# A change to a kernel

A Trainium2 kernel in Tile for eight cores. Each change is traced through the code before it is run; then its result is given, and at the end why.

## The inputs

From the reference program:

~~~python
D_MODEL = 1024
BATCH = 1
SEQ = 1024
DEPTH = 1
DEC_BATCH = 1
DEC_SEQ = 1024
PAST_LEN = 128
HEAD_DIM = 64
A_GROUPS = ((128, 1), (512, 4), (2048, 16))
A_HEADS_PER_GROUP = 4
A_HEADS = A_HEADS_PER_GROUP * len(A_GROUPS)
A_WIDTH = A_HEADS * HEAD_DIM
A_OUT = A_HEADS_PER_GROUP * HEAD_DIM
A_QBLOCK = 64
B_HEADS = 8
B_WIDTH = B_HEADS * HEAD_DIM
GRID_W = 64
NA_ROWS = 8
NA_COLS = 16
NA_QROWS = 8
NA_QCOLS = 16
ROPE_THETA = 500000.0
ROPE_DIMS = HEAD_DIM // 4
D_FF = 4 * D_MODEL
IN_COLS = 3 * A_WIDTH + 3 * B_WIDTH + 2 * D_MODEL
LN_EPS = 1e-5
DEEPNORM_ALPHA = (2.0 * DEPTH) ** 0.25
DEEPNORM_BETA = (8.0 * DEPTH) ** -0.25
NEG_INF = -1e30
kernel_name = "hybrid_dilated_neighbourhood_encoder"
_drawn_inputs = setup_float32
def setup_float32(seed: int = 0) -> dict:
    key = jax.random.key(0)
    ks = jax.random.split(key, 16)
    def nrm(k, shape, scale):
        return jax.random.normal(k, shape, jnp.float32) * scale
    return {
        'x_prompt': nrm(ks[0], (BATCH, SEQ, D_MODEL), 1.0),
        'x_sample': nrm(ks[1], (DEC_BATCH, DEC_SEQ, D_MODEL), 1.0),
        'w_in': nrm(ks[2], (DEPTH, D_MODEL, IN_COLS), D_MODEL ** -0.5),
        'b_gate': nrm(ks[3], (DEPTH, 2, D_MODEL), 0.1),
        'w_branch_a': nrm(ks[4], (DEPTH, A_OUT, D_MODEL), A_OUT ** -0.5),
        'w_branch_b': nrm(ks[5], (DEPTH, B_WIDTH, D_MODEL), B_WIDTH ** -0.5),
        'w_out': nrm(ks[6], (DEPTH, D_MODEL, D_MODEL), DEEPNORM_BETA * D_MODEL ** -0.5),
        'rel_pos_bias': nrm(ks[7], (DEPTH, B_HEADS, 2 * NA_ROWS - 1, 2 * NA_COLS - 1), 0.1),
        'ln1_g': 1.0 + nrm(ks[8], (DEPTH, D_MODEL), 0.02),
        'ln1_b': nrm(ks[9], (DEPTH, D_MODEL), 0.02),
        'w_ff1': nrm(ks[10], (DEPTH, D_MODEL, D_FF), D_MODEL ** -0.5),
        'b_ff1': nrm(ks[11], (DEPTH, D_FF), 0.02),
        'w_ff2': nrm(ks[12], (DEPTH, D_FF, D_MODEL), DEEPNORM_BETA * D_FF ** -0.5),
        'b_ff2': nrm(ks[13], (DEPTH, D_MODEL), 0.02),
        'ln2_g': 1.0 + nrm(ks[14], (DEPTH, D_MODEL), 0.02),
        'ln2_b': nrm(ks[15], (DEPTH, D_MODEL), 0.02),
    }
def setup_float32(seed=0):
    import zlib
    import numpy as np
    out = dict(_drawn_inputs(seed))
    spreads = {}
    factors = {'b_gate': 25.655,
     'rel_pos_bias': 8.0,
     'ln1_g': 7.681,
     'ln1_b': 7.326,
     'b_ff1': 19.572,
     'b_ff2': 120.487,
     'ln2_g': 24.19,
     'ln2_b': 23.892}
    for name, (base, spread) in spreads.items():
        noise = np.random.default_rng([zlib.crc32(name.encode()), seed]).standard_normal(out[name].shape)
        drawn = base * np.exp(spread * noise) if base else spread * noise
        out[name] = jnp.asarray(drawn.astype(out[name].dtype))
    for name, factor in factors.items():
        out[name] = (out[name] * factor).astype(out[name].dtype)
    return out
def setup_inputs():
    return {k: jnp.asarray(v).astype(jnp.bfloat16) for k, v in setup_float32(0).items()}
~~~

## The kernel

This version passes the check below.

~~~python
import numpy as np
import concourse.bass as bass
from concourse import mybir
from concourse.kernels.custom_comms.operand import get_peer_info
from concourse.libnrt import PhysicalAddress, logical_to_physical_core_id
BF = mybir.dt.bfloat16
F32 = mybir.dt.float32
ACT = mybir.ActivationFunctionType
ALU = mybir.AluOpType
NEG = -1e30
ALPHA = 2.0 ** 0.25
EPS = 1e-5
RG = [list(range(8))]
PW = 48
FA = 102
def input_shard_spec():
    return {}
def _np_bf16(a):
    import ml_dtypes
    return np.ascontiguousarray(np.asarray(a, dtype=np.float32).astype(ml_dtypes.bfloat16))
CCOLS = [(0, 23), (8, 31), (24, 31), (40, 24)]
CLO = [8, 0, 0, 0]
def _consts():
    half = 8
    inv = 500000.0 ** (-np.arange(half, dtype=np.float64) / half)
    ang = np.arange(1024, dtype=np.float64)[None, :] * inv[:, None]
    C = np.concatenate([np.cos(ang), np.cos(ang)], 0)
    S = np.concatenate([-np.sin(ang), np.sin(ang)], 0)
    rope = np.concatenate([C, S], 1)
    ident = np.eye(128)
    p = np.arange(128)[:, None]
    kk = np.arange(256)[None, :]
    m0 = np.where(np.abs(kk - 64 - p) <= 64, 0, NEG)
    m1a = np.where(np.abs(kk - p) <= 64, 0, NEG)
    m1b = np.where(np.abs(kk - 128 - p) <= 64, 0, NEG)
    k1 = np.arange(128)[None, :]
    m2 = np.where((k1 % 2) == (p % 2), 0, NEG)
    small = np.concatenate([ident, m0, m1a, m1b, m2, ident[::-1]], 1)
    mb = []
    for Rr in range(2):
        for Cc in range(4):
            r = 8 * Rr + p // 16
            c = 16 * Cc + p % 16
            c0, n = CCOLS[Cc]
            kr = (4 * Rr + np.arange(12))[None, :, None]
            kc = (c0 + np.arange(n))[None, None, :]
            wr = np.clip(r - 4, 0, 8)[:, :, None]
            wc = np.clip(c - 8, 0, 48)[:, :, None]
            ok = (kr >= wr) & (kr < wr + 8) & (kc >= wc) & (kc < wc + 16)
            mb.append(np.where(ok, 0, NEG).reshape(128, -1))
    maskb = np.concatenate(mb, 1)
    return _np_bf16(rope), _np_bf16(small), _np_bf16(maskb)
def kernel(tc, ins, outs):
    nc = tc.nc
    rope_c, small_c, maskb_c = _consts()
    rope_d = nc.inline_tensor(rope_c, name="rope_c")
    small_d = nc.inline_tensor(small_c, name="small_c")
    maskb_d = nc.inline_tensor(maskb_c, name="maskb_c")
    TB = maskb_c.shape[1]
    win = ins["w_in"][0].rearrange("(k p) f -> p k f", p=128)
    stgA = nc.dram_tensor("stgA", [1024, FA], F32)
    stgB = nc.dram_tensor("stgB", [1024, 128], BF)
    vbd = nc.dram_tensor("vbd", [1024, 192], BF)
    rpbd = nc.dram_tensor("rpbd", [2, 24 * PW], BF)
    from contextlib import ExitStack
    es = ExitStack()
    with es:
        P = es.enter_context(tc.tile_pool(name="persist", bufs=1))
        PS = es.enter_context(tc.tile_pool(name="ps", bufs=1, space=bass.MemoryType.PSUM))
        def ps_mm(shape, dt=F32):
            return PS.tile(shape, dt, tag="mm", name="mm", bufs=3)
        def ps_s(shape, dt=F32):
            return PS.tile(shape, dt, tag="s", name="s", bufs=2)
        def ps_t(shape, dt=BF):
            return PS.tile(shape, dt, tag="t", name="t", bufs=3)
        def ps_v(shape, dt=F32):
            return PS.tile(shape, dt, tag="t", name="t", bufs=3)
        small = P.tile([128, 1152], BF, name="small")
        xown = P.tile([128, 2, 1024], BF, name="xown")
        vecs = P.tile([128, 64], F32, name="vecs")
        hb = P.tile([128, 16], F32, name="hb")
        halfc = P.tile([128, 1], F32, name="halfc")
        nc.gpsimd.memset(halfc[:], -0.5)
        x1T = P.tile([128, 8, 256], BF, name="x1T")
        ident = small[:, 0:128]
        m0 = small[:, 128:384]
        m1 = [small[:, 384:640], small[:, 640:896]]
        m2 = small[:, 896:1024]
        J = small[:, 1024:1152]
        M = es.enter_context(tc.tile_pool(name="mid", bufs=1))
        KB = 1024
        wout = M.tile([128, 8, 1024], BF, name="wout", offset=0)
        mergedT = M.tile([128, 8, 256], BF, name="mergedT", offset=16 * KB)
        wbr = M.tile([128, 6, 1024], BF, name="wbr", offset=20 * KB)
        attnT = M.tile([128, 6, 256], BF, name="attnT", offset=32 * KB)
        sg = M.tile([128, 8, 512], BF, name="sg", offset=35 * KB)
        E = ExitStack()
        EP = E.enter_context(tc.tile_pool(name="early", bufs=1))
        WX = E.enter_context(tc.tile_pool(name="wgx", bufs=1))
        E1 = ExitStack()
        EA = E1.enter_context(tc.tile_pool(name="early1", bufs=1, side="right"))
        xT = EA.tile([128, 8, 1024], BF, name="xT")
        wqkv = EA.tile([128, 8, 960], BF, name="wqkv")
        rope = EA.tile([128, 2048], BF, name="rope")
        maskb = EA.tile([128, TB], BF, name="maskb")
        Eb = EA.tile([128, 2, 16 * PW], BF, name="Eb")
        Er = EA.tile([128, 2, 16 * PW], BF, name="Er")
        rp = EA.tile([2, 24, PW], BF, name="rp")
        vBn = EA.tile([128, 8, 192], BF, name="vBn")
        xoT = EP.tile([128, 8, 256], BF, name="xoT")
        Tb = EP.tile([128, 2, TB], BF, name="Tb")
        vecr = EP.tile([64, 128], BF, name="vecr")
        q01 = EP.tile([128, 1024], BF, name="q01")
        kz = [EP.tile([128, 1024], BF, tag=f"u{g}", name=f"kz{g}", bufs=1) for g in range(2)]
        q2 = EP.tile([128, 1024], BF, name="q2")
        k2 = EP.tile([128, 1024], BF, name="k2")
        qB = EP.tile([128, 1024], BF, name="qB")
        kBz = [EP.tile([128, 1024], BF, name=f"kBz{h}") for h in range(2)]
        nc.gpsimd.memset(kz[0][64:128, :], 0.0)
        nc.gpsimd.memset(kz[1][0:64, :], 0.0)
        nc.gpsimd.memset(q2[64:128, :], 0.0)
        nc.gpsimd.memset(k2[64:128, :], 0.0)
        nc.gpsimd.memset(kBz[0][64:128, :], 0.0)
        nc.gpsimd.memset(kBz[1][0:64, :], 0.0)
        vg0 = EP.tile([128, 9, 64], BF, name="vg0")
        vg1 = EP.tile([128, 8, 64], BF, name="vg1")
        vg2 = EP.tile([128, 8, 64], BF, name="vg2")
        vB = [EP.tile([128, 128], BF, name=f"vB{i}") for i in range(16)]
        oA = [EP.tile([128, 8, 34], F32, name=f"oA{g}") for g in range(3)]
        oB = EP.tile([128, 8, 128], BF, name="oB")
        got = {}
        def et(shape, dt, tag, bufs=2):
            return EP.tile(shape, dt, tag=tag, name=tag, bufs=bufs)
        es.enter_context(tc.manual_schedule(engines={mybir.EngineType.SP, mybir.EngineType.PE, mybir.EngineType.DVE, mybir.EngineType.Activation}))
        warm = EP.tile([128, 512], BF, name="warm")
        nc.vector.memset(warm[:], 0.0)
        pws = [ps_s([128, 512]) for _ in range(2)]
        for n in range(13):
            nc.tensor.matmul(pws[n > 6][:], warm[:, 0:128], warm[:], start=True, stop=True)
        woken = EP.tile([128, 1], F32, name="woken")
        nc.vector.memset(rp[:], 0.0)
        nc.vector.memset(rope[:, 0:1024], 1.0)
        nc.vector.memset(rope[:, 1024:2048], 0.0)
        pid = nc.partition_id()
        j = pid % 4
        nc.gpsimd.dma_start(rp[:, 4:19, 8:39], ins["rel_pos_bias"][0, bass.ds(j * 2, 2), :, :])
        nc.gpsimd.dma_start(rpbd[:, :], rp[:].rearrange("h a b -> h (a b)"))
        def ldx(*bounds):
            with tc.If(pid < 4) as br:
                for lo, hi in zip(bounds, bounds[1:]):
                    nc.sync.dma_start_transpose(out=xT[:, :, lo:hi], in_=ins["x_prompt"][0, lo:hi, :])
            with br.Else():
                for lo, hi in zip(bounds, bounds[1:]):
                    nc.sync.dma_start_transpose(out=xT[:, :, lo:hi], in_=ins["x_sample"][0, lo:hi, :])
        def ldq(a, off, n, step, w, eng=nc.sync):
            for i in range(n):
                eng.dma_start(wqkv[:, :, a + i * w:a + (i + 1) * w], win[:, :, bass.ds(j * w + off + i * step, w)])
        if True:
            ldq(0, 0, 2, 256, 64)
            nc.scalar.copy(woken[:], pws[0][:, 0:1])
            ldq(128, 768, 2, 256, 64, nc.scalar)
            ldx(0, 256)
            ldx(256, 384, 512)
            ldq(256, 512, 2, 768, 64)
            for p0 in (0, 64):
                nc.sync.dma_start(rope[p0:p0 + 16, :], rope_d[:, :])
            ldq(768, 2048, 1, 256, 64)
            ldq(832, 3328, 1, 512, 128)
            ldx(512, 768, 1024)
            ldq(640, 1536, 1, 256, 64)
            nc.sync.dma_start(small[:], small_d[:, :])
            ldq(704, 1792, 1, 256, 64)
            ldq(384, 2304, 2, 512, 128)
            for s, nm in enumerate(("x_prompt", "x_sample")):
                nc.sync.dma_start_transpose(out=xoT[:, :, s * 128:(s + 1) * 128], in_=ins[nm][0, bass.ds(pid * 128, 128), :])
            nc.sync.dma_start(xown[:, 0, :], ins["x_prompt"][0, bass.ds(pid * 128, 128), :])
            nc.sync.dma_start(xown[:, 1, :], ins["x_sample"][0, bass.ds(pid * 128, 128), :])
            nc.sync.dma_start(vecr[0:16, :], ins["b_gate"][0].rearrange("g (k p) -> (g k) p", p=128))
            nc.sync.dma_start(vecr[16:24, :], ins["ln1_g"][0].rearrange("(k p) -> k p", p=128))
            nc.sync.dma_start(vecr[24:32, :], ins["ln1_b"][0].rearrange("(k p) -> k p", p=128))
            nc.sync.dma_start(vecr[32:64, :], ins["b_ff1"][0].rearrange("(k p) -> k p", p=128))
            nc.sync.dma_start(maskb[:], maskb_d[:, :])
            for h in range(2):
                src = bass.AP(rpbd, h * 24 * PW, [[PW, 8], [1, 16], [1, 16 * PW]])
                nc.sync.dma_start(Er[:, h, :], src)
            wg = [WX.tile([128, 2048], BF, name=f"wg{k}", offset=k * 4 * KB) for k in range(8)]
            def ldg(*ks):
                for k in ks:
                    nc.sync.dma_start(wg[k][:], win[:, k, 3840:5888])
            ldg(0)
        def proj1(hf, jobs, parts=((0, 512),)):
            pss = [ps_mm([128, 512]) for _ in jobs]
            for c, (lo, w) in enumerate(parts):
                for ps, (a, evac) in zip(pss, jobs):
                    for k in range(8):
                        nc.tensor.matmul(ps[:, lo:lo + w], wqkv[:, k, a:a + 128], xT[:, k, hf * 512 + lo:hf * 512 + lo + w],
                                         start=(k == 0), stop=(k == 7))
                        if k == 4:
                            flush()
                    if c == len(parts) - 1:
                        evac(ps, hf)
        pend = []
        filling = []
        exchanged = []
        def flush():
            while pend:
                pend.pop(0)[1]()
        SWAP = list(range(8, 16)) + list(range(8)) + list(range(16, 32))
        def rope_evac(dsts):
            def f(ps, hf):
                sl = slice(hf * 512, (hf + 1) * 512)
                raw = EA.tile([128, 512], BF, tag="raw", name="raw", bufs=2)
                nc.scalar.copy(raw[:], ps[:])
                rot = EA.tile([128, 512], BF, tag="t2", name="t2", bufs=1)
                t1 = EA.tile([128, 512], BF, tag="t1", name="t1", bufs=2)
                def both():
                    nc.vector.tensor_mul(rot[:], rot[:], rope[:, 1024 + hf * 512:1024 + (hf + 1) * 512])
                def put(p0, n, dst, d0):
                    nc.vector.tensor_add(dst[d0:d0 + n, sl], t1[p0:p0 + n, :], rot[p0:p0 + n, :])
                e1 = nc.vector if filling else nc.gpsimd
                work = [lambda: nc.vector.stream_shuffle(rot[:], raw[:], SWAP),
                        lambda: e1.tensor_mul(t1[:], raw[:], rope[:, hf * 512:(hf + 1) * 512]), both]
                work += [lambda d=d: put(*d) for d in dsts]
                for i, w in enumerate(work):
                    pend.append([-2 * i, w])
            return f
        def kB_evac(ps, hf):
            hs = slice(hf * 512, (hf + 1) * 512)
            nc.scalar.copy(kBz[0][0:64, hs], ps[0:64, :])
            nc.scalar.copy(kBz[1][64:128, hs], ps[64:128, :])
        ev01 = [(0, rope_evac([(0, 128, q01, 0)])), (128, rope_evac([(0, 64, kz[0], 0), (64, 64, kz[1], 64)])),
                (256, rope_evac([(0, 64, q2, 0), (64, 64, k2, 0)]))]
        def vB_part(groups):
            for t2 in groups:
                psv = ps_mm([128, 2, 192])
                for t in range(2):
                    for k in range(8):
                        nc.tensor.matmul(psv[:, t, :], xT[:, k, (t2 * 2 + t) * 128:(t2 * 2 + t + 1) * 128],
                                         wqkv[:, k, 768:960], start=(k == 0), stop=(k == 7))
                        if k % 4 == 3:
                            yield 400
                (nc.vector.tensor_copy if filling else nc.scalar.copy)(vBn[:, t2 * 2:t2 * 2 + 2, :], psv[:])
        proj1(0, ev01[0:2], ((0, 256), (256, 128), (384, 128)))
        proj1(0, ev01[2:3])
        for n, _ in enumerate(vB_part((0, 1))):
            if n == 2:
                flush()
        proj1(1, ev01[0:1], ((0, 256), (256, 256)))
        proj1(1, ev01[1:2])
        def vchunk(ps_ap, lhs, a, n):
            for k in range(8):
                nc.tensor.matmul(ps_ap, lhs(k), wqkv[:, k, a:a + n], start=(k == 0), stop=(k == 7))
        psv = ps_mm([128, 8, 64])
        for i in range(1, 8):
            o = 64 + 128 * (i - 1)
            vchunk(psv[:, i, :], lambda k: xT[:, k, o:o + 128], 640, 64)
            if i == 4:
                flush()
        nc.scalar.copy(vg0[:, 1:8, :], psv[:, 1:8, :])
        psv = ps_mm([64, 2, 64])
        for i, o in ((0, 0), (1, 960)):
            vchunk(psv[:, i, :], lambda k: xT[:, k, o:o + 64], 640, 64)
        nc.scalar.copy(vg0[0:64, 0:9:8, :], psv[:])
        filling.append(True)
        def f_v(dst, view, a):
            psv = ps_mm([128, 8, 64])
            for i in range(8):
                for k in range(8):
                    nc.tensor.matmul(psv[:, i, :], view(i, k), wqkv[:, k, a:a + 64], start=(k == 0), stop=(k == 7))
                    if k % 4 == 3:
                        yield 140
            nc.vector.tensor_copy(dst[:], psv[:])
        def f_proj(a, evac, side=None, hfs=(0, 1)):
            for hf in hfs:
                ps = ps_mm([128, 512])
                for k in range(8):
                    nc.tensor.matmul(ps[:], wqkv[:, k, a:a + 128], xT[:, k, hf * 512:(hf + 1) * 512],
                                     start=(k == 0), stop=(k == 7))
                    yield 263
                    if side is not None and k % 4 == 3:
                        next(side, None)
                        yield 200
                evac(ps, hf)
        def q_evac(ps, hf):
            for Cc in range(4):
                nc.scalar.copy(qB[:, (hf * 4 + Cc) * 128:(hf * 4 + Cc + 1) * 128].rearrange("p (r c) -> p r c", c=16),
                               ps[:].rearrange("p (r c) -> p r c", c=64)[:, :, 16 * Cc:16 * Cc + 16])
        def f_vB():
            yield from vB_part((2, 3))
            nc.sync.dma_start(vbd[:, :].rearrange("(t p) f -> p t f", p=128), vBn[:])
            ldg(1, 2)
            nc.sync.dma_start(vg2[:], vbd[:, 0:64].rearrange("(m r) f -> m r f", r=8))
            ldg(3, 4)
            for half in range(4):
                for Cc in range(4):
                    c0, n = CCOLS[Cc]
                    eng = nc.sync if Cc % 2 else nc.gpsimd
                    eng.dma_start(vB[half * 4 + Cc][0:4 * n, :],
                                      vbd[:, :].rearrange("(r c) f -> r c f", c=64)[4 * half:4 * half + 4, c0:c0 + n, 64:192])
            ldg(5, 6, 7)
            nc.sync.dma_start(wbr[:, 0:2, :], ins["w_branch_a"][0].rearrange("(k p) f -> p k f", p=128))
            nc.sync.dma_start(wbr[:, 2:6, :], ins["w_branch_b"][0].rearrange("(k p) f -> p k f", p=128))
        offs = {}
        off = 0
        for Rr in range(2):
            for Cc in range(4):
                offs[(Rr, Cc)] = off
                off += 12 * CCOLS[Cc][1]
        def f_bias():
            for h in range(2):
                for q in range(2):
                    ps = ps_mm([128, 8 * PW])
                    nc.tensor.matmul(ps[:], J, Er[:, h, q * 8 * PW:(q + 1) * 8 * PW], start=True, stop=True)
                    nc.scalar.mul(Eb[:, h, q * 8 * PW:(q + 1) * 8 * PW], ps[:], 8.0)
                    yield
            for Rr in range(2):
                for Cc in range(4):
                    c0, n = CCOLS[Cc]
                    off = offs[(Rr, Cc)]
                    for h in range(2):
                        ev = Eb[:, h, :].rearrange("p (a b) -> p a b", b=PW)
                        ev = ev[:, 4 - 4 * Rr:16 - 4 * Rr, CLO[Cc]:CLO[Cc] + n]
                        nc.gpsimd.tensor_add(Tb[:, h, off:off + 12 * n].rearrange("p (a b) -> p a b", b=n), ev,
                                             maskb[:, off:off + 12 * n].rearrange("p (a b) -> p a b", b=n))
        tg = [EP.tile([128, 8, 64], BF, name=f"tg{g}") for g in range(3)]
        def combine():
            rA = got["A"]
            st = rA[:].bitcast(BF).rearrange("p r (g f) -> p r g f", f=68)
            stf = rA[:].rearrange("p r (g f) -> p r g f", f=34)
            cf = EP.tile([128, 8, 3], F32, name="cf")
            mm_ = EP.tile([128, 8], F32, name="mmx")
            nc.vector.tensor_copy(cf[:], stf[:, :, :, 32])
            nc.vector.tensor_reduce(mm_[:], cf[:], mybir.AxisListType.X, ALU.min)
            nc.vector.tensor_sub(cf[:], mm_[:].unsqueeze(2).to_broadcast([128, 8, 3]), cf[:])
            nc.scalar.activation(cf[:], cf[:], ACT.Exp)
            dn = EP.tile([128, 8, 3], F32, name="dn")
            nc.vector.tensor_mul(dn[:], cf[:], stf[:, :, :, 33])
            ds_ = EP.tile([128, 8], F32, name="ds_")
            nc.vector.tensor_reduce(ds_[:], dn[:], mybir.AxisListType.X, ALU.add)
            nc.vector.reciprocal(ds_[:], ds_[:])
            nc.vector.tensor_mul(cf[:], cf[:], ds_[:].unsqueeze(2).to_broadcast([128, 8, 3]))
            for g in range(3):
                nc.vector.tensor_mul(tg[g][:], st[:, :, g, 0:64], cf[:, :, g].unsqueeze(2).to_broadcast([128, 8, 64]))
            nc.vector.tensor_add(tg[0][:], tg[0][:], tg[1][:])
            nc.vector.tensor_add(tg[0][:], tg[0][:], tg[2][:])
        def transposes_A():
            for s in range(2):
                pt = ps_s([128, 2, 128], BF)
                for k in range(2):
                    nc.tensor.transpose(pt[:, k, :], tg[0][:, 4 * s + 2 * k:4 * s + 2 * k + 2, :].rearrange("p a b -> p (a b)"), ident)
                nc.scalar.copy(attnT[:, 0:2, s * 128:(s + 1) * 128], pt[:])
        def transposes_B():
            rB = got["B"]
            for s in range(2):
                pt = ps_t([128, 4, 128], BF)
                for k in range(4):
                    got["trB"] = nc.tensor.transpose(pt[:, k, :], rB[:, 4 * s + k, :], ident).ins.name
                nc.vector.tensor_copy(attnT[:, 2:6, s * 128:(s + 1) * 128], pt[:])
        def f_xo():
            pvv = ps_t([128, 64], BF)
            nc.tensor.transpose(pvv[:], vecr[:], ident[0:64, 0:64])
            nc.vector.tensor_copy(vecs[:], pvv[:])
            nc.vector.tensor_scalar(hb[:], vecs[:, 0:16], 0.5, None, ALU.mult)
            yield 70
        def f_gates():
            for f in range(8):
                if f == 7:
                    transposes_A()
                ps = ps_mm([128, 512])
                th = et([128, 512], BF, "thm", 2)
                for g in range(2):
                    if f == 7 and g == 1:
                        assert exchanged
                        transposes_B()
                    for k in range(8):
                        nc.tensor.matmul(ps[:, g * 256:(g + 1) * 256], wg[k][:, g * 1024 + f * 128:g * 1024 + (f + 1) * 128],
                                         xoT[:, k, :], start=(k == 0), stop=(k == 7))
                        if k % 2 == 1:
                            yield 270
                def tanh(f=f, ps=ps, th=th):
                    for g in range(2):
                        nc.scalar.activation(th[:, g * 256:(g + 1) * 256], ps[:, g * 256:(g + 1) * 256], ACT.Tanh,
                                             bias=hb[:, g * 8 + f:g * 8 + f + 1], scale=0.5)
                pend.append([1, tanh])
                pend.append([-8, lambda f=f, th=th: nc.vector.tensor_scalar(sg[:, f, :], th[:], 0.5, 0.5, ALU.mult, ALU.add)])
                if f == 4:
                    combine()
        bias = f_bias()
        fillers = [
            ("vB", f_vB()),
            ("vg1", f_v(vg1, lambda i, k: xT[:, k, :].rearrange("p (s r) -> p r s", r=4)[:, i // 2, 128 * (i % 2):128 * (i % 2) + 128], 704)),
            ("qk2", f_proj(256, ev01[2][1], None, (1,))),
            ("xo", f_xo()),
            ("qB", f_proj(384, q_evac, bias)),
            ("kB", f_proj(512, kB_evac, bias)),
            ("gates", f_gates()),
        ]
        done = set()
        seen = set()
        credit = [0.0]
        def step():
            name, gen = fillers[0]
            try:
                c = next(gen)
                for p in pend:
                    p[0] += 1
                for p in [p for p in pend if p[0] > 3]:
                    pend.remove(p)
                    p[1]()
                return c
            except StopIteration:
                done.add(name)
                fillers.pop(0)
                return 0
        def fill(ns):
            credit[0] += ns
            while fillers and credit[0] > 0:
                credit[0] -= step()
        def require(*names):
            if all(n in seen for n in names):
                return
            seen.update(names)
            while not all(n in done for n in names):
                step()
            flush()
        def block(q, k, mask, nk, chunks, fin, den, alt=False):
            c = {}
            def s1():
                ps = ps_s([128, nk])
                nc.tensor.matmul(ps[:], q(), k(), start=True, stop=True)
                st = ps
                negm = et([128, 1], F32, "negm", 4)[:, 0:1] if den is None else den[0]
                nc.vector.tensor_tensor_reduce(out=st[:, 0:nk], in0=ps[:], in1=mask, scale=-0.125, scalar=3e38,
                                               op0=ALU.add, op1=ALU.min, accum_out=negm)
                pb = et([128, 384], BF, "pb", 3)
                d = et([128, 1], F32, "den", 4)[:, 0:1] if den is None else den[1]
                nc.scalar.activation(pb[:, 0:nk], st[:, 0:nk], ACT.Exp, scale=-1.0, bias=negm, accum_out=d)
                c["pb"], c["d"] = pb, d
            def s2():
                pb = c["pb"]
                pt = ps_t([128, 3, 128], BF)
                ptb = et([128, 3, 128], BF, "ptb", 3)
                cpy = nc.scalar.copy if alt else nc.vector.tensor_copy
                o = 0
                for ci, (n, v) in enumerate(chunks):
                    nc.tensor.transpose(pt[0:n, ci, :], pb[:, o:o + n], ident)
                    o += n
                if all(ch[0] == chunks[0][0] for ch in chunks):
                    n = chunks[0][0]
                    cpy(ptb[0:n, 0:len(chunks), :], pt[0:n, 0:len(chunks), :])
                else:
                    for ci, (n, v) in enumerate(chunks):
                        cpy(ptb[0:n, ci, :], pt[0:n, ci, :])
                c["ptb"] = ptb
            def s3():
                pv = ps_v([128, 64])
                for ci, (n, v) in enumerate(chunks):
                    nc.tensor.matmul(pv[:], c["ptb"][0:n, ci, :], v, start=(ci == 0), stop=(ci == len(chunks) - 1))
                fin(pv, c["d"])
            return s1, s2, s3
        def finA(g, i):
            def f(pv, d):
                nc.scalar.copy(oA[g][:, i, 0:32].bitcast(BF), pv[:])
                if i == 7:
                    if g == 0:
                        nc.gpsimd.dma_start(stAv[0].rearrange("(b p) f -> p b f", p=128), oA[0][:])
                    elif g == 1:
                        for h in range(2):
                            nc.sync.dma_start(stAv[1][512 * h:512 * h + 512, :].rearrange("(p r) f -> p r f", r=4),
                                                oA[1][:].rearrange("p (r h) f -> p h r f", h=2)[:, h])
                    else:
                        nc.sync.dma_start(stAv[2].rearrange("(p i) f -> p i f", i=8), oA[2][:])
                        exchange_A()
            return f
        def exchange_A():
            rA = got["A"] = EP.tile([128, 8, FA], F32, tag="u0", name="rA", bufs=1)
            with tc.collective(replica_groups=RG, shared_outs=[rA[:]], sems=1) as cc:
                (recv,) = cc.sems
                inc = cc.remote_dma_broadcast_einops(rA[:], stgA[:, :], remote_sem=recv, rearrange="R (S p) f -> S p R f")
                cc.wait_inc(recv, inc, acquire=[rA[:]])
        def stA(g, i):
            return (oA[g][:, i, 32:33], oA[g][:, i, 33:34])
        def finB(i, h):
            def f(pv, d):
                rc = et([128, 1], F32, "rc", 4)
                nc.vector.reciprocal(rc[:], d)
                if h == 0:
                    nc.scalar.mul(oB[:, i, 0:64], pv[:], rc[:, 0:1])
                else:
                    nc.vector.tensor_scalar(oB[:, i, 64:128], pv[:], rc[:, 0:1], None, ALU.mult)
                if h == 1:
                    Rr, Cc = i // 4, i % 4
                    dst = stgB[:, :].rearrange("(r c) f -> r c f", c=64)[8 * Rr:8 * Rr + 8, 16 * Cc:16 * Cc + 16, :]
                    nc.sync.dma_start(dst, oB[:, i, :])
            return f
        stAv = [stgA[:, g * 34:(g + 1) * 34] for g in range(3)]
        q1v = q01[:].rearrange("p (s r) -> p r s", r=4)
        k1v = kz[1][:].rearrange("p (s r) -> p r s", r=4)
        q2v = q2[:].rearrange("p (m r) -> p r m", r=8)
        k2v = k2[:].rearrange("p (m r) -> p r m", r=8)
        qBv = qB[:].rearrange("p (b q) -> p b q", q=128)
        kBv = [kBz[h][:].rearrange("p (r c) -> p r c", c=64) for h in range(2)]
        jobs = []
        for i in range(8):
            lo, hi = max(0, 128 * i - 64), min(1024, 128 * i + 192)
            ch = [(64 if c in (0, 8) else 128, vg0[0:64 if c in (0, 8) else 128, c, :]) for c in (i, i + 1)]
            mo = lo - (128 * i - 64)
            jobs.append(((), block(lambda i=i: q01[:, 128 * i:128 * i + 128], lambda lo=lo, hi=hi: kz[0][:, lo:hi],
                                   m0[:, mo:mo + hi - lo], hi - lo, ch, finA(0, i), stA(0, i)), 670))
        for i in range(8):
            r, h = i // 2, i % 2
            jobs.append((("vg1",) if i < 7 else ("vg1", "qk2"), block(lambda r=r, h=h: q1v[:, r, 128 * h:128 * h + 128], lambda r=r: k1v[:, r, :], m1[h], 256,
                                         [(128, vg1[:, 2 * r, :]), (128, vg1[:, 2 * r + 1, :])], finA(1, i), stA(1, i)), 670))
        for i in range(8):
            jobs.append((("vB", "qk2"), block(lambda i=i: q2v[:, i, :], lambda i=i: k2v[:, i, :], m2, 128,
                                               [(128, vg2[:, i, :])], finA(2, i), stA(2, i)), 670))
        for Rr in range(2):
            for Cc in range(4):
                c0, n = CCOLS[Cc]
                i = Rr * 4 + Cc
                for h in range(2):
                    o = offs[(Rr, Cc)]
                    ch = [(4 * n, vB[(Rr + a) * 4 + Cc][0:4 * n, 64 * h:64 * h + 64]) for a in range(3)]
                    jobs.append((("vB", "qB", "kB", "xo"),
                                 block(lambda h=h, i=i: qBv[:, i, :],
                                       lambda h=h, Rr=Rr, c0=c0, n=n: kBv[h][:, 4 * Rr:4 * Rr + 12, c0:c0 + n],
                                       Tb[:, h, o:o + 12 * n], 12 * n, ch, finB(i, h), None, alt=False), 430))
        def ldf(k, h, eng):
            return eng.dma_start(wff1[k][:, h * 2048:(h + 1) * 2048], ins["w_ff1"][0, k * 128:(k + 1) * 128, h * 2048:(h + 1) * 2048])
        e1_open = True
        N = len(jobs)
        for i in range(N + 3):
            w = jobs[min(i, N - 1)][2]
            if i < N:
                require(*jobs[i][0])
                if i >= 24 and e1_open:
                    e1_open = False
                    for _ in range(4):
                        step()
                    E1.close()
                    F1C = ExitStack()
                    F1 = F1C.enter_context(tc.tile_pool(name="ff1", bufs=1, side="right", reuse_waits="tile"))
                    wff1 = [F1.tile([128, 4096], BF, name=f"wff1_{k}") for k in range(8)]
                if i in (31, 34):
                    h = slice(0, 4) if i == 31 else slice(4, 8)
                    nc.scalar.dma_start(wout[:, h, :], ins["w_out"][0].rearrange("(k p) f -> p k f", p=128)[:, h, :])
                jobs[i][1][0]()
            fill(w / 2)
            if 0 <= i - 2 < N:
                jobs[i - 2][1][1]()
            fill(w / 2)
            if 0 <= i - 3 < N:
                jobs[i - 3][1][2]()
        rB = got["B"] = EP.tile([128, 8, 128], BF, tag="u1", name="rB", bufs=1)
        with tc.collective(replica_groups=RG, shared_outs=[rB[:]], sems=1) as cc:
            (recv,) = cc.sems
            inc = cc.remote_dma_broadcast_einops(rB[:], stgB[:, :], remote_sem=recv, rearrange="R (S p) f -> S p R f")
            cc.wait_inc(recv, inc, acquire=[rB[:]])
        exchanged.append(True)
        require("gates")
        flush()
        for h in range(2):
            for k in range(8):
                d = ldf(k, h, nc.sync)
                if h == 0 and k == 0:
                    tc.add_manual_dep(d.ins, got["trB"], mybir.DependencyInfo(mybir.DependencyClass.Sync, mybir.DependencyReason.DATA),
                                      reason="the exchange goes first")
        tms = [P.tile([128, 256], BF, name=f"tm{i}") for i in range(2)]
        tms += [M.tile([128, 256], BF, name=f"tm{2 + i}", offset=43 * KB + 512 * i) for i in range(2)]
        def branch(s, f):
            ps = (ps_mm if f % 2 else ps_s)([128, 256])
            fs = slice(f * 128, (f + 1) * 128)
            ts = slice(s * 128, (s + 1) * 128)
            for k in range(2):
                nc.tensor.matmul(ps[:, 0:128], wbr[:, k, fs], attnT[:, k, ts], start=(k == 0), stop=(k == 1))
            for k in range(2, 6):
                nc.tensor.matmul(ps[:, 128:256], wbr[:, k, fs], attnT[:, k, ts], start=(k == 2), stop=(k == 5))
            tm = tms[(8 * s + f) % 4]
            nc.vector.tensor_mul(tm[:].rearrange("p (g t) -> p g t", g=2), ps[:].rearrange("p (g t) -> p g t", g=2),
                                 sg[:, f, :].rearrange("p (g s t) -> p s g t", g=2, s=2)[:, s])
            nc.gpsimd.tensor_add(mergedT[:, f, ts], tm[:, 0:128], tm[:, 128:256])
        for f in range(8):
            branch(0, f)
        for f in range(4):
            branch(1, f)
        E.close()
        L = es.enter_context(tc.tile_pool(name="late", bufs=1, reuse_waits="tile"))
        wff2 = [L.tile([128, 4, 1024], BF, name=f"wff2_{k}") for k in range(8)]
        gb = L.tile([128, 5, 1024], BF, name="gb")
        z = [L.tile([128, 1024], F32, name=f"z{s}") for s in range(2)]
        xh = [L.tile([128, 1024], BF, name=f"xh{s}") for s in range(2)]
        def lt(shape, dt, tag, bufs=2):
            return L.tile(shape, dt, tag=tag, name=tag, bufs=bufs)
        for q in range(8):
            nc.sync.dma_start(wff2[q][:], ins["w_ff2"][0, q * 512:(q + 1) * 512, :].rearrange("(k p) f -> p k f", p=128))
        for i, nm in enumerate(["ln1_g", "ln1_b", "b_ff2", "ln2_g", "ln2_b"]):
            nc.sync.dma_start(gb[:, i, :], ins[nm][0:1, :].to_broadcast([128, 1024]))
        def ln_stats(stt):
            mv = lt([128, 2], F32, "mv")
            nc.vector.bn_aggr(mv[:], stt[:].rearrange("p a b -> p (a b)"))
            rs = lt([128, 1], F32, "rs")
            nc.vector.tensor_scalar(rs[:], mv[:, 1:2], EPS, None, ALU.add)
            nc.gpsimd.tensor_tensor(rs[:], rs[:], halfc[:], ALU.pow)
            return mv, rs
        stts = [lt([128, 3, 6], F32, f"stt{s}", 1) for s in range(2)]
        lnv = {}
        def wo(s, h, mid=None):
            for i, c0, n in ([(0, 0, 512)], [(1, 512, 256), (2, 768, 256)])[h]:
                ps = ps_mm([128, n])
                hs = slice(c0, c0 + n)
                for k in range(8):
                    nc.tensor.matmul(ps[:], mergedT[:, k, s * 128:(s + 1) * 128], wout[:, k, hs], start=(k == 0), stop=(k == 7))
                if i == 1 and mid is not None:
                    mid()
                nc.vector.scalar_tensor_tensor(z[s][:, hs], xown[:, s, hs], ALPHA, ps[:], ALU.mult, ALU.add)
                nc.vector.bn_stats(stts[s][:, i, :], z[s][:, hs])
            if h == 1:
                lnv[s] = ln_stats(stts[s])
        def norm(s):
            mv, rs = lnv[s]
            if s == 1:
                nc.vector.tensor_scalar(xh[s][:], z[s][:], mv[:, 0:1], rs[:, 0:1], ALU.subtract, ALU.mult)
                return
            nm = lt([128, 1], F32, "nm")
            nc.vector.scalar_tensor_tensor(nm[:], mv[:, 0:1], -1.0, rs[:], ALU.mult, ALU.mult)
            nc.vector.tensor_scalar(xh[s][:, 0:512], z[s][:, 0:512], mv[:, 0:1], rs[:, 0:1], ALU.subtract, ALU.mult)
            nc.scalar.activation(xh[s][:, 512:1024], z[s][:, 512:1024], ACT.Identity, bias=nm[:, 0:1], scale=rs[:, 0:1])
        def x1t(s):
            onA = (2, 5, 7) if s == 0 else (3, 6)
            lst = [[k for k in range(8) if k not in onA], list(onA)]
            pts = [ps_t([128, len(q), 128], BF) for q in lst]
            loc = {k: pts[i][:, q.index(k), :] for i, q in enumerate(lst) for k in q}
            for k in range(8):
                nc.tensor.transpose(loc[k], xh[s][:, k * 128:(k + 1) * 128], ident)
            for k in range(8):
                if k in onA:
                    nc.scalar.activation(x1T[:, k, s * 128:(s + 1) * 128], loc[k], ACT.Identity, bias=vecs[:, 24 + k:25 + k], scale=vecs[:, 16 + k:17 + k])
                else:
                    nc.vector.tensor_scalar(x1T[:, k, s * 128:(s + 1) * 128], loc[k], vecs[:, 16 + k:17 + k], vecs[:, 24 + k:25 + k], ALU.mult, ALU.add)
        def ff1(f, t0, n):
            ps = ps_mm([128, n])
            for k in range(8):
                nc.tensor.matmul(ps[:], wff1[k][:, f * 128:(f + 1) * 128], x1T[:, k, t0:t0 + n], start=(k == 0), stop=(k == 7))
            rl = lt([128, 256], BF, "rl", 3)
            nc.scalar.activation(rl[:, 0:n], ps[:], ACT.Relu, bias=vecs[:, 32 + f:33 + f])
            (nc.gpsimd if n == 128 and t0 == 0 else nc.vector).tensor_mul(hidT[:, f, t0:t0 + n], rl[:, 0:n], rl[:, 0:n])
        wo(0, 0)
        for f in range(4, 8):
            branch(1, f)
        wo(0, 1)
        norm(0)
        wo(1, 0)
        wo(1, 1, lambda: x1t(0))
        hidT = M.tile([128, 32, 256], BF, name="hidT", offset=20 * KB)
        xr = [M.tile([128, 1024], F32, name=f"xr{s}", offset=(36 + 4 * s) * KB) for s in range(2)]
        NF = 12
        norm(1)
        for f in range(NF):
            if f == NF - 4:
                x1t(1)
            ff1(f, 0, 128)
        for f in range(NF):
            ff1(f, 128, 128)
        for f in range(NF, 32):
            ff1(f, 0, 256)
        nc.vector.scalar_tensor_tensor(gb[:, 1, :], gb[:, 1, :], ALPHA, gb[:, 2, :], ALU.mult, ALU.add)
        nc.gpsimd.tensor_mul(xr[0][:], xh[0][:], gb[:, 0, :])
        nc.vector.scalar_tensor_tensor(xr[0][:], xr[0][:], ALPHA, gb[:, 1, :], ALU.mult, ALU.add)
        F1C.close()
        GP = es.enter_context(tc.tile_pool(name="gat", bufs=1, side="right", reuse_waits="tile"))
        gat = [GP.tile([128, 8, 1024], BF, name=f"gat{s}") for s in range(2)]
        gbs = {1: gb, 2: M.tile([128, 5, 512], BF, name="gbh", offset=0), 4: M.tile([128, 5, 256], BF, name="gbq", offset=5 * KB)}
        xq = M.tile([128, 1024], BF, name="xq", offset=8 * KB)
        stq = [M.tile([128, 6, 6], F32, name=f"stq{i}", offset=10 * KB + 512 * i) for i in range(2)]
        stc = [M.tile([128, 2, 6], F32, name=f"stc{i}", offset=11 * KB + 128 * i) for i in range(2)]
        stx = [M.tile([128, 2, 4, 6], F32, name=f"stx{i}", offset=12 * KB + 512 * i) for i in range(2)]
        blk = M.tile([128, 4, 6], F32, name="blk", offset=13 * KB)
        G = M.tile([128, 128], F32, name="G", offset=14 * KB)
        epsc = M.tile([128, 1], F32, name="epsc", offset=13 * KB + 512)
        nc.gpsimd.memset(epsc[:], EPS)
        nc.gpsimd.memset(blk[:], 0.0)
        for q in range(4):
            nc.gpsimd.memset(blk[32 * q:32 * q + 32, q, :], 1.0)
        nc.gpsimd.tensor_add(G[:, 0:64], ident[:, 0:64], ident[:, 64:128])
        nc.gpsimd.tensor_add(G[:, 96:128], G[:, 0:32], G[:, 32:64])
        for q in range(3):
            nc.gpsimd.tensor_copy(G[:, 32 * q:32 * q + 32], G[:, 96:128])
        xrd = M.tile([128, 256], BF, name="xrd", offset=15 * KB + 512)
        GROUPS = [(0, 32, 4, 0), (32, 32, 4, 256), (64, 64, 2, 512)]
        for nq in (2, 4):
            T, W = 128 // nq, 1024 // nq
            for q in range(nq):
                nc.vector.tensor_copy(gbs[nq][T * q:T * q + T, :, :], gb[T * q:T * q + T, :, W * q:W * q + W])
        for t0, T, nq, o in GROUPS:
            W = 1024 // nq
            for q in range(nq):
                nc.sync.dma_start(xq[T * q:T * q + T, o:o + W], xh[1][t0:t0 + T, W * q:W * q + W])
        for t0, T, nq, o in GROUPS:
            cs = slice(o, o + 1024 // nq)
            nc.gpsimd.tensor_mul(xr[1][:, cs], xq[:, cs], gbs[nq][:, 0, :])
            nc.vector.scalar_tensor_tensor(xrd[:] if t0 == 32 else xr[1][:, cs], xr[1][:, cs], ALPHA, gbs[nq][:, 1, :], ALU.mult, ALU.add)
        with tc.collective(replica_groups=RG, shared_outs=[gat[0][:], gat[1][:]], sems=5) as cc:
            def send(i, pieces, acq):
                recv = cc.sems[i]
                for arm in tc.SwitchCoreId([mybir.EngineType.Pool], n=128):
                    rank = arm.logical % 8
                    base = arm.logical - rank
                    phys = [PhysicalAddress.from_phys(logical_to_physical_core_id(base + r, 0)) for r in range(8)]
                    peer = [get_peer_info(phys[r], phys[0]) for r in range(8)]
                    if rank == 0:
                        if i == 0:
                            cc.wait_entry_barrier(synchronizes=[])
                        cc.wait_inc(recv, sum(bin(peer[r].peer_dma_mask).count("1") for r in range(1, 8)), acquire=[acq])
                    else:
                        me = peer[rank]
                        cc.remote_dma_fused([bass.RemoteDMATransfer(dma_engine_mask=me.peer_dma_mask, pieces=[
                            ([bass.Src(src)], [bass.Dst(dst[:, rank, :], rid=me.peer_routing_id, pnc=me.peer_pid, write_sem=recv.sem)])
                            for src, dst in pieces])])
            def stats2(mv):
                sd = lt([128, 1], F32, "sd")
                nc.scalar.activation(sd[:], mv[:, 1:2], ACT.Sqrt, bias=epsc[:, 0:1])
                return sd
            def out_ln(s, mv, zs, cols, gq, src=None):
                sd = stats2(mv)
                rs = lt([128, 1], F32, "rs")
                for j, (a, n) in enumerate(cols):
                    hs = slice(zs + a, zs + a + n)
                    nc.vector.scalar_tensor_tensor(z[s][:, hs], z[s][:, hs] if src is None else src, mv[:, 0:1], gq[:, 3, a:a + n], ALU.subtract, ALU.mult)
                    if j == 0:
                        nc.vector.reciprocal(rs[:], sd[:])
                    nc.vector.scalar_tensor_tensor(xh[s][:, hs], z[s][:, hs], rs[:, 0:1], gq[:, 4, a:a + n], ALU.mult, ALU.add)
            for c0, n in ((0, 512), (512, 384), (896, 128)):
                ps = ps_mm([128, n])
                for f in range(32):
                    nc.tensor.matmul(ps[:], hidT[:, f, 0:128], wff2[f // 4][:, f % 4, c0:c0 + n], start=(f == 0), stop=(f == 31))
                nc.vector.tensor_add(z[0][:, c0:c0 + n], ps[:], xr[0][:, c0:c0 + n])
                w = 256 if c0 == 0 else 128
                for q in range(n // w):
                    nc.vector.bn_stats(stq[0][:, (q if c0 == 0 else c0 // 128 - 2 + q), :], z[0][:, c0 + q * w:c0 + (q + 1) * w])
            mv = lt([128, 2], F32, "mv")
            nc.vector.bn_aggr(mv[:], stq[0][:].rearrange("p a b -> p (a b)"))
            out_ln(0, mv, 0, [(0, 512), (512, 512)], gb)
            for h in range(2):
                hs = slice(512 * h, 512 * h + 512)
                send(h, [(xh[0][:, hs], gat[0][:, :, hs])], gat[0][:, :, hs])
                nc.scalar.dma_start(outs[0][0, 0:128, hs], xh[0][:, hs], cond=pid < 1)
                nc.sync.dma_start(outs[0][0, 128:1024, hs].rearrange("(r p) f -> p r f", p=128), gat[0][:, 1:8, hs], cond=pid < 1)
            def ff2(t0, T, nq, o, c0, n, mid=None, at=20):
                W = 1024 // nq
                ps = ps_mm([128, n])
                if t0 == 32:
                    for q in range(nq):
                        nc.tensor.matmul(ps[T * q:T * q + T, :], ident[:, T * q:T * q + T], xrd[:], start=True, stop=False)
                for f in range(32):
                    if f == at and mid is not None:
                        mid()
                    for q in range(nq):
                        nc.tensor.matmul(ps[T * q:T * q + T, :], hidT[:, f, 128 + t0:128 + t0 + T],
                                         wff2[f // 4][:, f % 4, W * q + c0:W * q + c0 + n], start=(f == 0 and t0 != 32), stop=(f == 31))
                if t0 == 32:
                    return ps[:]
                zs = slice(o + c0, o + c0 + n)
                nc.vector.tensor_add(z[1][:, zs], ps[:], xr[1][:, zs])
                return z[1][:, zs]
            def finish(t0, T, nq, o, mv, src=None):
                W = 1024 // nq
                out_ln(1, mv, o, [(0, W)], gbs[nq], src)
                send({0: 2, 64: 3, 32: 4}[t0], [(xh[1][T * q:T * q + T, o:o + W], gat[1][t0:t0 + T, :, W * q:W * q + W]) for q in range(nq)], gat[1][t0:t0 + T, :, :])
                for q in range(nq):
                    eng = nc.sync if q % 2 == 0 else nc.scalar
                    eng.dma_start(outs[1][0, t0:t0 + T, W * q:W * q + W], xh[1][T * q:T * q + T, o:o + W], cond=pid < 1)
                nc.sync.dma_start(outs[1][0, 128:1024, :].rearrange("(r p) f -> p r f", p=128)[t0:t0 + T], gat[1][t0:t0 + T, 1:8, :], cond=pid < 1)
            def share(j, i, pst):
                nc.tensor.matmul(pst[:, 24 * i:24 * i + 24], G[:], stx[j][:, i, :, :].rearrange("p a b -> p (a b)"), start=True, stop=True)
            def quarter(j, mid=None):
                zz = ff2(*GROUPS[j], 0, 256, mid)
                nc.vector.bn_stats(stc[j][:, 0, :], zz)
                nc.vector.tensor_mul(stx[j][:, 0, :, :], blk[:], stc[j][:, 0:1, :].to_broadcast([128, 4, 6]))
                return zz
            def close(j, src):
                pst = ps_v([128, 24])
                share(j, 0, pst)
                mv = lt([128, 2], F32, "mv")
                nc.vector.bn_aggr(mv[:], pst[:])
                finish(*GROUPS[j], mv, src)
            quarter(0)
            st = stq[1]
            for i, (c0, n) in enumerate(((0, 384), (384, 128))):
                zz = ff2(*GROUPS[2], c0, n, (lambda: close(0, None)) if i == 0 else None)
                nc.vector.bn_stats(st[:, i, :], zz)
                for h in range(2):
                    nc.vector.tensor_copy(st[64 * h:64 * h + 64, 2 + i, :], st[64 - 64 * h:128 - 64 * h, i, :])
            mv = lt([128, 2], F32, "mv")
            nc.vector.bn_aggr(mv[:], st[:, 0:4, :].rearrange("p a b -> p (a b)"))
            finish(*GROUPS[2], mv)
            close(1, quarter(1))
~~~

## The check

Each version is built for the chip and then run in the instruction-level simulator with its race detector on. The run must end, and the outputs must be finite and agree with the reference within bounds. A version can fail by a data race, a semaphore race, a deadlock, NaN or inf, wrong values, a read of memory that it has not written, or a refusal by the build. The simulator fills memory that was never written with NaN and refuses most reads of bytes that still belong to an earlier tile. Tile gives a tile its slot at its first write; tiles of one tag take their slots in the order in which the code first writes them, while other ready work may be reordered; a deadlock over slots is found when the kernel is built.

## Change 1, to the kernel above

~~~diff
--- before.py
+++ after.py
@@ -162,10 +162,10 @@
             ldx(0, 256)
             ldx(256, 384, 512)
             ldq(256, 512, 2, 768, 64)
+            ldq(768, 2048, 1, 256, 64)
+            ldq(832, 3328, 1, 512, 128)
             for p0 in (0, 64):
                 nc.sync.dma_start(rope[p0:p0 + 16, :], rope_d[:, :])
-            ldq(768, 2048, 1, 256, 64)
-            ldq(832, 3328, 1, 512, 128)
             ldx(512, 768, 1024)
             ldq(640, 1536, 1, 256, 64)
             nc.sync.dma_start(small[:], small_d[:, :])
@@ -425,6 +425,7 @@
             flush()
         def block(q, k, mask, nk, chunks, fin, den, alt=False):
             c = {}
+            byd = den is not None and all(n == 128 for n, _ in chunks)
             def s1():
                 ps = ps_s([128, nk])
                 nc.tensor.matmul(ps[:], q(), k(), start=True, stop=True)
@@ -432,12 +433,16 @@
                 negm = et([128, 1], F32, "negm", 4)[:, 0:1] if den is None else den[0]
                 nc.vector.tensor_tensor_reduce(out=st[:, 0:nk], in0=ps[:], in1=mask, scale=-0.125, scalar=3e38,
                                                op0=ALU.add, op1=ALU.min, accum_out=negm)
-                pb = et([128, 384], BF, "pb", 3)
+                pb = EA.tile([128, 256], BF, tag="pbA", name="pbA", bufs=5) if byd else et([128, 384], BF, "pb", 3)
                 d = et([128, 1], F32, "den", 4)[:, 0:1] if den is None else den[1]
                 nc.scalar.activation(pb[:, 0:nk], st[:, 0:nk], ACT.Exp, scale=-1.0, bias=negm, accum_out=d)
                 c["pb"], c["d"] = pb, d
             def s2():
                 pb = c["pb"]
+                if byd:
+                    c["ptb"] = EA.tile([128, 2, 128], BF, tag="ptbA", name="ptbA", bufs=7)
+                    nc.sync.dma_start_transpose(out=c["ptb"][:, 0:len(chunks), :], in_=pb[:, 0:nk])
+                    return
                 pt = ps_t([128, 3, 128], BF)
                 ptb = et([128, 3, 128], BF, "ptb", 3)
                 cpy = nc.scalar.copy if alt else nc.vector.tensor_copy
@@ -457,11 +462,13 @@
                 for ci, (n, v) in enumerate(chunks):
                     nc.tensor.matmul(pv[:], c["ptb"][0:n, ci, :], v, start=(ci == 0), stop=(ci == len(chunks) - 1))
                 fin(pv, c["d"])
-            return s1, s2, s3
+            return s1, s2, s3, byd
+        left = [8, 8, 8]
         def finA(g, i):
             def f(pv, d):
                 nc.scalar.copy(oA[g][:, i, 0:32].bitcast(BF), pv[:])
-                if i == 7:
+                left[g] -= 1
+                if left[g] == 0:
                     if g == 0:
                         nc.gpsimd.dma_start(stAv[0].rearrange("(b p) f -> p b f", p=128), oA[0][:])
                     elif g == 1:
@@ -529,11 +536,14 @@
             return eng.dma_start(wff1[k][:, h * 2048:(h + 1) * 2048], ins["w_ff1"][0, k * 128:(k + 1) * 128, h * 2048:(h + 1) * 2048])
         e1_open = True
         N = len(jobs)
+        late = {}
+        for i, jb in enumerate(jobs):
+            late.setdefault(i + (6 if jb[1][3] else 3), []).append(jb[1][2])
         for i in range(N + 3):
             w = jobs[min(i, N - 1)][2]
             if i < N:
                 require(*jobs[i][0])
-                if i >= 24 and e1_open:
+                if i >= 30 and e1_open:
                     e1_open = False
                     for _ in range(4):
                         step()
@@ -545,12 +555,14 @@
                     h = slice(0, 4) if i == 31 else slice(4, 8)
                     nc.scalar.dma_start(wout[:, h, :], ins["w_out"][0].rearrange("(k p) f -> p k f", p=128)[:, h, :])
                 jobs[i][1][0]()
+                if jobs[i][1][3]:
+                    jobs[i][1][1]()
             fill(w / 2)
-            if 0 <= i - 2 < N:
+            if 0 <= i - 2 < N and not jobs[i - 2][1][3]:
                 jobs[i - 2][1][1]()
             fill(w / 2)
-            if 0 <= i - 3 < N:
-                jobs[i - 3][1][2]()
+            for s3 in late.get(i, ()):
+                s3()
         rB = got["B"] = EP.tile([128, 8, 128], BF, tag="u1", name="rB", bufs=1)
         with tc.collective(replica_groups=RG, shared_outs=[rB[:]], sems=1) as cc:
             (recv,) = cc.sems
~~~

### Trace

1. The hunks in order.
 - Load order: `ldq(768, …)` and `ldq(832, …)` move ahead of the two `rope` loads on `nc.sync`.
 - `block` gains `byd`.
 - In `s1`, `pb` may come from pool `EA`, tag `pbA`, [128,256] BF, 5 slots.
 - In `s2`, a `byd` block issues `nc.sync.dma_start_transpose` from `pb` into `EA` tag `ptbA`, [128,2,128] BF, 7 slots. It skips the PSUM tag `t` transpose and the copy.
 - `block` returns a fourth value; `left` replaces `i == 7` in `finA`.
 - `late` schedules `s3` at i+6 or i+3; `E1.close()` moves from i=24 to i=30; `s2` of a `byd` block runs directly after its `s1`.

2. Load order. The moved loads write `wqkv` columns 768:960; the rope loads write rows 0:16 and 64:80 of `rope`. The tiles are distinct, and both DVE memsets of `rope` still precede its DMA in the code. The readers, `vB_part` and `rope_evac`, come later in the code and get tracked dependencies. Only timing changes.

3. Which blocks are `byd`? Group 0 gives 64 to chunk c when c is 0 or 8. Job 0 has (64,128) and job 7 has (128,64): false. Jobs 1 to 6 have (128,128): true, with lo=128i-64, hi=128i+192, nk=256. Jobs 8 to 15 have nk=256 with two chunks. Jobs 16 to 23 have nk=128 with one. Jobs 24 to 39 have `den` None: false. So nk = 128·len(chunks) in every `byd` block, and Exp writes `pb[:, 0:nk]` entirely before the transpose reads it.

4. Does the transposed layout match what `s3` reads? The old path made `ptb[p, ci, t] = pb[t, 128·ci + p]`. The loads `out=xT[:, :, lo:hi]`, `in_=x[lo:hi, :]` are consumed as `xT[p, k, t] = x[t, 128k+p]`. The new call has the same form: out [128, nk/128, 128], in [128, nk]. Block ci therefore lands in `ptb[:, ci, :]`, and the matmul with `v` of chunk ci contracts the same keys. The values agree.

5. Is the operand legal? The Trainium skill's DMA page asks for HWDGE, an SBUF destination, a 2-byte dtype, a partition count that is a multiple of 16, and 32-byte alignment. Here SP issues it, bf16, 128 partitions, into 512-byte slots. The VectorE page lists the xbar path at 128×128 as going to SBUF. No condition is broken by the SBUF source, although the skill gives no separate SBUF-source rule for this form.

6. Two transposing streams in flight would corrupt each other. Every `dma_start_transpose` (`ldx`, `xoT`, the new one) is on `nc.sync`; the ACT and Pool DMAs are plain. That leaves one stream.

7. Slots of `ptbA`. At iteration i, block i writes its tile, then `s3` of i-6 runs at the end. At i=14, tiles 8 to 14 are live: seven. At i=15 the tile of 8 has already been consumed at i=14. In group 0, jobs 1 to 6 are consumed at 7 to 12; the eighth allocation, job 9, reuses job 1's slot, read at 7. The last, job 23, reuses job 16's, consumed at 22. No write needs a slot whose reader comes later in program order.

8. Slots of `pbA`: the Exp of the fifth block later waits for an SP transpose issued four `byd` blocks earlier. SP, PE, DVE and ACT keep code order, and each transpose's source was written earlier in that order, so this adds no cycle. SP loads from `f_vB` (`vbd`, `vg2`) may make it late, but those depend only on earlier instructions or on the vBn copy, which precedes them.

9. Does every `s3` run exactly once? `late` has keys 3 (job 0), 7 to 12 (jobs 1 to 6), 10 also (job 7), 14 to 29 (jobs 8 to 23), 27 to 42 (jobs 24 to 39). N=40, so the range ends at 42. Ordinary `s2` runs at i-2, before its `s3`. For job 0: `s1` at 0, `s2` at 2, `s3` at 3.

10. `finA` order. Job 7 finishes at 10 but job 6 at 12, so the old `i == 7` test would have fired early. `left[0]` reaches 0 at 12, `left[1]` at 21, `left[2]` at 29. Each store follows all eight copies and accumulators of its `oA`. `exchange_A` follows both other stores in code; its source `stgA` is tracked.

11. Could `combine()` run before `got["A"]` exists at i=29? Filler costs before gates: 3200+2240+2104+70+5008+5008 = 17630 ns. Through i=23 the credit is 24·670 = 16080, so gates has not begun; `require` at 24 finishes the rest. From 24 to 29 come 6·430 = 2580 ns, about ten yields of 270. `combine` comes after five f's of eight yields, 40 yields. Through 42 the loop gives 8170 ns plus four steps, about 34 yields. So `combine` runs later, in `require("gates")`, with `rA` present. `exchanged` is also set before that.

12. `E1.close()` at 30. The last `EA` allocation is at 23 and the last `ptbA` read is emitted at 29, before the close. Gates reads `wg`, `xoT` and `hb`, none in `EA`. `wff1` is first written by `ldf` after gates, and `reuse_waits="tile"` makes it wait for the old readers. The wout loads at 31 and 34 touch `M` only.

13. Space. `EA` before: 16384+15360+4096+5232+3072+3072+2304+3072, plus 5120 for raw, t2 and t1: 57712 bytes. New: 5·512+7·512 = 6144, giving 63856. `wff1` later takes 8·8192 = 65536 on the same right side while `EP`, `WX`, `M` and `P` are still open, and that fits already. 63856 is below it by 1680 bytes, more than padding of the small tiles adds. No overflow.

14. Transposes next to remote DMA: the Trainium skill warns of a hang. The last new transpose is job 23's, whose result is consumed in `s3` at 29, upstream of the `oA[2]` store and so of this core's send. The collective over `rA` follows on every core. A peer that finishes early could send while another core still transposes, but the collective is opened with `shared_outs=[rA[:]]`, and Tile serializes transposes against remote sends. The printed lines show no path around that.

15. Removed waits: the PSUM `t` tile and its copies go from `byd` blocks only. `s3` now waits on the DMA's completion through `ptbA`, a tracked tile. `ps_v` still rotates three slots in code order.

16. Forecast: the riskiest new access is the SP transpose into `ptbA` read six iterations later by PE; seven slots and the i+6 schedule close it exactly. The SBUF-source transpose and its nearness to the exchange leave some doubt. The version is expected to pass.

Verdict before the run: it passes the check (chance of passing: 77 in 100).

### Result

The version passed the check.

## Why change 1 passed

A near version read memory that it had not written, or went out of bounds:

~~~text
concourse.bass_interp.WorkerFailure: Worker process crashed during simulation: 1 (exit code 1), 2 (exit code 1), 3 (exit code 1), 4 (exit code 1), 5 (exit code 1), 6 (exit code 1), 7 (exit code 1), 8 (exit code 1)
Worker 1 raised RuntimeError: Attempt to read data for sbuf tensor oA0_168 (id: 55) accessed memory that's partially uninitialized
(The other workers' errors are in this exception's `raised`, and on stderr.)
~~~

From that version to this one:

~~~diff
--- before.py
+++ after.py
@@ -464,8 +464,10 @@
                 fin(pv, c["d"])
             return s1, s2, s3, byd
+        left = [8, 8, 8]
         def finA(g, i):
             def f(pv, d):
                 nc.scalar.copy(oA[g][:, i, 0:32].bitcast(BF), pv[:])
-                if i == 7:
+                left[g] -= 1
+                if left[g] == 0:
                     if g == 0:
                         nc.gpsimd.dma_start(stAv[0].rearrange("(b p) f -> p b f", p=128), oA[0][:])
~~~

The easiest place to break is the store of `oA[0]`. The change mixes two delays inside group 0: jobs 1 to 6 are `byd` and run `s3` at i+6, while jobs 0 and 7 run it at i+3. Job 7 therefore runs `finA` at iteration 10, after job 4, while jobs 5 and 6 follow at 11 and 12.

With `if i == 7:` the Pool store of `oA[0][:]` is emitted at 10, before the `nc.scalar.copy` into `oA[0][:, i, 0:32]` for i = 5 and 6. The near version's message names `oA0_168` as "partially uninitialized". The message does not name the instruction, but the printed code reads `oA[0]` in only one other place, Exp's `bias=negm`, which `s1` has just written; the read is that store. Columns 32:34 come from `s1` and are already written.

`left[g] -= 1` and `if left[g] == 0:` move the store to the eighth call, at 12. Tile takes dependencies from the history of a tile's accesses, so a read waits only for writers emitted before it, and this read must be emitted after all eight.

Elsewhere seven `ptbA` slots match the six-iteration delay, and all new transposes stay on `nc.sync`.

The trace in hindsight. The forecast was right. Step 10 decided it: "the old `i == 7` test would have fired early" is exactly the near version's failure.

Step 8 is false in "issued four `byd` blocks earlier": with `bufs=5` a block reuses the `pbA` slot of the block five earlier, so it waits for that transpose. The conclusion about cycles stands.

Step 14 is right that Tile serializes transposes against remote sends, but it does not say how that bears on a write that arrives from an early peer. What orders this core's own send is the chain from job 23's transpose through `s3` and the `oA[2]` store. No core sends its slice while its own new transposes are in flight, and the Trainium skill's cycle condition needs a remote write sent beside a transpose on the sending core. That condition counts remote semaphore updates too, and the printed lines do not show when the collective issues any of those.

The run settles step 5's doubt about the SBUF source for build and simulator only; chip behaviour is not run.

To carry over. When a change gives members of one group different delays, check every "last member" test that triggers a read of the group's shared buffer: the highest index may no longer finish last.
